# A change to a kernel

A Trainium2 kernel in raw Bass. Each change is traced through the code before it is run; then its result is given, and at the end why.

## The inputs

From the reference program:

~~~python
D_MODEL = 2048
BATCH = 1
SEQ = 256
DEPTH = 1
POOL_WINDOWS = (2, 4, 8, 16)
POOL_GROUP = D_MODEL // 8
POOL_WIDTH = POOL_GROUP * len(POOL_WINDOWS)
ATTN_HEADS = 16
ATTN_KV_HEADS = 4
ATTN_HEAD_DIM = 64
ATTN_WINDOW = 128
ATTN_BLOCK = 128
Q_WIDTH = ATTN_HEADS * ATTN_HEAD_DIM
KV_WIDTH = ATTN_KV_HEADS * ATTN_HEAD_DIM
RET_HEADS = 4
RET_KEY_DIM = 256
RET_VALUE_DIM = 512
RET_CHUNK = 128
RQK_WIDTH = RET_HEADS * RET_KEY_DIM
RV_WIDTH = RET_HEADS * RET_VALUE_DIM
FFN_HIDDEN = 5632
RMS_EPS = 1e-6
N_BRANCHES = 3
IN_SPLITS = (POOL_WIDTH, Q_WIDTH, KV_WIDTH, KV_WIDTH, RQK_WIDTH, RQK_WIDTH, RV_WIDTH, RV_WIDTH)
IN_WIDTH = int(sum(IN_SPLITS))
IN_OFFSETS = tuple(int(o) for o in np.cumsum(IN_SPLITS)[:-1])
kernel_name = "hybrid_gated_pool_swa_retention_macaron"
_drawn_inputs = setup_inputs
def setup_inputs(seed: int = 0) -> dict:
    key = jax.random.key(seed)
    ks = jax.random.split(key, 32)
    f32 = jnp.float32
    def dense(k, shape, fan_in):
        return jax.random.normal(k, shape, f32) * (fan_in ** -0.5)
    def gain(k, shape):
        return 1.0 + 0.05 * jax.random.normal(k, shape, f32)
    L, D, F = DEPTH, D_MODEL, FFN_HIDDEN
    return {
        "x": jax.random.normal(ks[0], (BATCH, SEQ, D), f32),
        "ffn1_pre": gain(ks[1], (L, D)),
        "ffn1_up": dense(ks[2], (L, D, 2 * F), D),
        "ffn1_down": dense(ks[3], (L, F, D), F),
        "ffn1_post": gain(ks[4], (L, D)),
        "mix_pre": gain(ks[5], (L, D)),
        "w_in": dense(ks[6], (L, D, IN_WIDTH), D),
        "pool_w": dense(ks[7], (L, len(POOL_WINDOWS), POOL_GROUP, POOL_GROUP), POOL_GROUP),
        "pool_scale": gain(ks[8], (L, POOL_WIDTH)),
        "attn_sinks": jax.random.normal(ks[9], (L, ATTN_HEADS), f32),
        "ret_norm": gain(ks[10], (L, RV_WIDTH)),
        "w_pool_out": dense(ks[11], (L, POOL_WIDTH, D), POOL_WIDTH),
        "w_attn_out": dense(ks[12], (L, Q_WIDTH, D), Q_WIDTH),
        "w_ret_out": dense(ks[13], (L, RV_WIDTH, D), RV_WIDTH),
        "w_gate": dense(ks[14], (L, D, N_BRANCHES * D), D),
        "w_out": dense(ks[15], (L, D, D), D),
        "mix_post": gain(ks[16], (L, D)),
        "ffn2_pre": gain(ks[17], (L, D)),
        "ffn2_up": dense(ks[18], (L, D, 2 * F), D),
        "ffn2_down": dense(ks[19], (L, F, D), F),
        "ffn2_post": gain(ks[20], (L, D)),
    }
def setup_inputs(seed=0):
    import zlib
    import numpy as np
    out = dict(_drawn_inputs(seed))
    spreads = {}
    factors = {'ret_norm': 3.008, 'ffn2_post': 3.634, 'pool_scale': 3.216, 'attn_sinks': 2.86}
    for name, (base, spread) in spreads.items():
        noise = np.random.default_rng([zlib.crc32(name.encode()), seed]).standard_normal(out[name].shape)
        drawn = base * np.exp(spread * noise) if base else spread * noise
        out[name] = __import__('jax').numpy.asarray(drawn.astype(out[name].dtype))
    for name, factor in factors.items():
        out[name] = (out[name] * factor).astype(out[name].dtype)
    return out
~~~

## The kernel

This version passes the check below. Parts that the changes do not touch are left out, as marked.

~~~python
import concourse.bass as bass
from concourse import mybir
from contextlib import ExitStack
P = 128
D = 2048
SEQ = 256
MT = SEQ // P
FFN = 5632
STRIP = 512
CH = D // STRIP
SLOTS = 4
KG = 2
LINE = 512
EPS = 1e-6
POOL_WINDOWS = (2, 4, 8, 16)
PG = 256
HEADS = 16
KVH = 4
QPK = HEADS // KVH
DH = 64
RKD = 256
RVD = 512
OFF_XP, OFF_K, OFF_RQ, OFF_RV, OFF_RG = 0, 2048, 2560, 4608, 6656
KD, KF = D // P, FFN // P
GD = KD // KG
GF = KF // KG
GH = GD // 2
# ... lines 28 to 34 stand in the diff
NST = NUP - 1
S_TILES = 2 * NQUAD
S_K0 = KD - S_TILES
SECTIONS = [("first0", 1, 2 * GD, 2), ("up0", NST, 2 * GD, 2), ("down0", CH // 2, 2 * GF, 2),
            ("kv", 1, GD, 1), ("heads", KVH, 4 * GD, 4), ("merge", CH, 4 * GD + 2 * GH, 6), ("out", CH // 2, 2 * GD, 2),
            ("first1", 1, 2 * GD, 2), ("up1", NST, 2 * GD, 2), ("down1", CH // 2, 2 * GF, 2)]
def section_starts():
    groups, strips, g, s = {}, {}, 0, 0
    for name, iters, ng, ns in SECTIONS:
        groups[name], strips[name] = (g, ng), (s, ns)
        g, s = g + iters * ng, s + iters * ns
    return groups, strips
SQ = 32
SPLIT_PIECES = ("x0", "x1", "x2", "merged", "ret", "pool", "pv1", "pv0")
def bank_uses():
    uses, count = {}, [0, 0, 0, 0]
    splits, count_split = {}, [0, 0, 0, 0]
    def use(piece, *banks):
        for b in banks:
            uses.setdefault((piece, b), []).append(count[b])
            count[b] += 1
            if piece in SPLIT_PIECES:
                splits.setdefault((piece, b), []).append(count_split[b])
                count_split[b] += 1
    def transposed(name):
        for m in range(MT):
            use(name, 0, 1, 2, 3)
    use("gains", 3)
    def strassen(f):
        use(f"s{f}", 2, 3)
        for _ in range(NST):
            use(f"p{f}", 0, 1, 2, 3)
    transposed("x0")
    strassen(0)
    transposed("x1")
    use("k", 0, 1)
    for g in range(KVH):
        if g:
            use("ret", 0, 1)
# ... lines 74 to 87 left out
def hybrid_trunk(nc, t, out):
    f32, f32r = mybir.dt.float32, mybir.dt.float32r
    ALU, ACT, AX = mybir.AluOpType, mybir.ActivationFunctionType, mybir.AxisListType
    ds = bass.ds
    G0, S0 = section_starts()
    USES, SPLITS = bank_uses()
    def grouped(w):
        return w.rearrange("(g kk p) n -> g p kk n", kk=KG, p=P)
    up = [grouped(t["ffn1_up"][0]), grouped(t["ffn2_up"][0])]
# ... lines 97 to 101 left out
    with ctx:
# ... lines 103 to 115 left out
        w_raw = sb("w_raw", [P, SLOTS, KG * STRIP], f32)
        w_hi = sb("w_hi", [P, SLOTS, KG * STRIP], f32r)
        w_lo = sb("w_lo", [P, SLOTS, KG * STRIP], f32r)
# ... lines 119 to 218 left out
        w_rounded = sem("w_rounded")
# ... lines 220 to 275 left out
        lo_landed = [sem(f"lo_landed{r}") for r in range(len(DMA_REST))]
        def group(sec, i, n):
            return G0[sec][0] + i * G0[sec][1] + n
# ... lines 279 to 296 left out
        def wait_strip(eng, sec, i, n):
            eng.wait_ge(w_used, group(sec, i, n) + 1 + SLOTS)
# ... lines 299 to 309 left out
        def half_bank(c, half):
            j = 2 * c + half
# ... lines 312 to 314 left out
        def y_of(y, c, m):
            return y[:, ds(4 * c, 4), m * P:(m + 1) * P]
# ... lines 317 to 329 left out
        QUAD_GATE = {ng: j for j, (ng, nu, k) in enumerate(QUADS)}
        QUAD_UP = {nu: j for j, (ng, nu, k) in enumerate(QUADS)}
        T_SLOT = (1, 0, 1)
        COMBINED = ("u4", "hid")
        def wait_combined(eng, f, i, what):
            eng.wait_ge(combined, len(COMBINED) * (NST * f + i) + COMBINED.index(what) + 1)
        def w_cols(sec, n):
            return slice(STRIP, KG * STRIP) if sec in ("up0", "up1") and n in QUAD_UP else slice(0, KG * STRIP)
        def t_pair(a, j, pair):
            return a[:, T_SLOT[j], 2 * pair:2 * pair + 2, :]
        def by_dma(sec, n):
            return sec in ("up0", "up1") and n in DMA_REST
        def wait_lo_landed(eng, sec, i, n):
            eng.wait_ge(lo_landed[DMA_REST.index(n)], 16 * (NST * ("up0", "up1").index(sec) + i + 1))
        T_AT = {ng - 3 + pair: (j, pair) for j, (ng, nu, k) in enumerate(QUADS) for pair in range(2)}
        def wait_quad_used(eng, f, i, j):
            eng.wait_ge(t_used, quad(f, i, j) + 3)
        DVE_CHUNKS = (CH, CH, CH)
        def wait_h(eng, blk, m, c):
            on_dve = DVE_CHUNKS[blk]
            if c < on_dve:
                eng.wait_ge(h_ready, MT * sum(DVE_CHUNKS[:blk]) + m * on_dve + c + 1)
            else:
                eng.wait_ge(h_ready_pool, MT * sum(CH - d for d in DVE_CHUNKS[:blk]) + m * (CH - on_dve) + c - on_dve + 1)
        MEAN = {"pre0": 0, "post0": 1, "pre1": 3, "o": 4, "post1": 4 + KVH, "pre2": 6 + KVH, "post2": 7 + KVH}
        MEAN_ROW = {"pre0": 0, "post0": 1, "pre1": 2, "o": 3, "post1": 4, "pre2": 5, "post2": 6}
        AHEAD = {"down0": 0, "merge": CH // 2, "out": CH // 2 + CH, "down1": CH + CH}
        SQUARES, at = {}, 0
        for name, sets in (("pre0", 1), ("down0", CH), ("pre1", 1), ("out", CH), ("pre2", 1), ("down1", CH)):
            SQUARES[name], at = at, at + sets * MT
        NCONST = 7
        ctx.enter_context(nc.allow_non_contiguous_dma(reason="a few KB of gains, one element for each partition"))
        block = ctx.enter_context(nc.Block())
        def per_k_tile(v):
            return v.rearrange("(k p) -> p k", p=P)
        def by_k_tile(v):
            return v.rearrange("(k p) -> k p", p=P)
        def wait_last_y(eng, blk, m):
            if m == 0:
                eng.wait_ge(y_ready, (blk + 1) * CH // 2)
            else:
                wait_strip_read(eng, ("down0", "out", "down1")[blk], CH // 2 - 1, 1)
        @block.sync
        def _(sp):
# ... lines 374 to 380 stand in the diff
            def slot(s):
                return w_raw[:, s, :].rearrange("p (kk n) -> p kk n", kk=KG)
            def load_two_blocks(sec, i, n, src0, src1):
                s, half = n % SLOTS, STRIP // 2
                sp.wait_ge(w_split, group(sec, i, n) + 1)
                sp.dma_start(slot(s)[:, :, 0:half], src0).then_inc(w_landed[s], 16)
                sp.dma_start(slot(s)[:, :, half:], src1).then_inc(block1_landed[s], 16)
            def up_loads(f):
                for n in range(2 * GD):
                    load(f"first{f}", 0, n, up[f][n % GD][:, :, (n // GD) * FFN:(n // GD) * FFN + STRIP])
                    if f == 0 and n in (0, 1, 3, 4):
                        if n == 0:
                            load_x_cols(0, STRIP // 2, x_first_landed)
                            load_x_cols(STRIP // 2, STRIP, x_landed[0])
                        else:
                            load_x((n + 2) // 2)
                source = {n: (k, 0) for n, k in PLAIN_GATE}
                source.update({n: (k, FFN) for n, k in PLAIN_UP})
                for ng, nu, k in QUADS:
                    source[ng], source[nu] = (k, 0), (k, FFN)
                with sp.Fori(0, NST) as i:
                    for n in range(2 * GD):
                        if n - SLOTS in QUAD_GATE:
                            sp.wait_ge(t_summed, 3 * (quad(f, i, QUAD_GATE[n - SLOTS]) + 1))
                            sp.sem_inc(slot_summed, 1)
                        if n - SLOTS in QUAD_UP:
                            sp.wait_ge(t_summed, 3 * (quad(f, i, QUAD_UP[n - SLOTS]) + 1))
                            sp.sem_inc(slot_summed, 1)
                        k, half = source[n]
                        load(f"up{f}", i, n, up[f][k][:, :, ds(i * STRIP + STRIP + half, STRIP)])
                    sp.wait_ge(t_summed, 3 * (quad(f, i, NQUAD - 1) + 1))
# ... lines 412 to 418 stand in the diff
                    for n in range(2 * GF):
                        load(f"down{f}", i, n, down[f][n % GF][:, :, ds((2 * i + n // GF) * STRIP, STRIP)])
            def load_x_cols(lo, hi, landed):
                cols = slice(lo, hi)
                sp.dma_start(h[:, :, cols], t["x"][0].rearrange("(m p) n -> p m n", p=P)[:, :, cols]).then_inc(landed, 16)
            def load_x(c):
                load_x_cols(c * STRIP, (c + 1) * STRIP, x_landed[c])
            def store(m, c):
                wait_h(sp, 2, m, c)
                sp.dma_start(out[0][m * P:(m + 1) * P, c * STRIP:(c + 1) * STRIP],
                             h[:, m, c * STRIP:(c + 1) * STRIP]).then_inc(out_landed, 16)
            up_loads(0)
            down_loads(0)
            for n in range(GD):
                load("kv", 0, n, w_in[n][:, :, OFF_K:OFF_K + STRIP])
            with sp.Fori(0, KVH) as g:
                for n in range(4 * GD):
                    strip, k = n // GD, n % GD
                    if strip < 2:
                        off = OFF_XP if strip == 0 else OFF_RQ
                        load_two_blocks("heads", g, n, w_in[k][:, :, ds(g * PG + off, PG)],
                                        w_in[k][:, :, ds(g * PG + (off + KVH * PG), PG)])
                    else:
                        off = OFF_RV if strip == 2 else OFF_RG
                        load("heads", g, n, w_in[k][:, :, ds(g * RVD + off, STRIP)])
            with sp.Fori(0, CH) as c:
                n = 0
                for br in range(3):
                    for k in range(GD):
                        load("merge", c, n, w_gate[k][:, :, ds(c * STRIP + br * D, STRIP)])
                        n += 1
                    for k in range(GD if br == 2 else GH):
                        load("merge", c, n, w_branch[br][k][:, :, ds(c * STRIP, STRIP)])
                        n += 1
            with sp.Fori(0, CH // 2) as i:
                for n in range(2 * GD):
                    load("out", i, n, w_out[n % GD][:, :, ds((2 * i + n // GD) * STRIP, STRIP)])
            up_loads(1)
            down_loads(1)
            for m in range(MT):
                for c in range(CH):
                    store(m, c)
            sp.wait_ge(out_landed, 16 * MT * CH)
        @block.gpsimd
        def _(pool):
            def on_all(v, n):
                return v.rearrange("(a n) -> a n", a=1).broadcast_to([P, n])
            pool.memset(minus_half[:, :], -0.5).then_inc(setup_done, 1)
            pool.wait_ge(x_landed[CH - 1], 16)
            for f, name in ((1, "mix_pre"), (2, "ffn2_pre")):
                pool.dma_start(pre_gain[:, f, :], per_k_tile(t[name][0])).then_inc(consts_landed, 16)
            pool.dma_start(ret_gain[:, :], per_k_tile(t["ret_norm"][0])).then_inc(consts_landed, 16)
            pool.dma_start(pool_gain[:, :], per_k_tile(t["pool_scale"][0])).then_inc(consts_landed, 16)
            pool.dma_start(dist[:, :], t["c_dist"]).then_inc(consts_landed, 16)
            pool.dma_start(neg_slope[:, :], t["c_neg_slope"]).then_inc(consts_landed, 16)
            pool.dma_start(sink[:, :], on_all(t["attn_sinks"][0], HEADS)).then_inc(consts_landed, 16)
            pool.wait_ge(setup_done, 1)
            def rsqrt(what, dst, g=0):
                pool.wait_ge(mean_ready, MEAN[what] + g + 1)
                pool.tensor_tensor(dst, mean_sq[:, MEAN_ROW[what], :], minus_half[:, :], ALU.pow).then_inc(rs_ready, 1)
            def turn_hidden(f, p):
                pool.wait_ge(blocks_turned, turns(f, p))
                pool.sem_inc(turn_begun, 1)
                for q in range(NQ):
# ... lines 483 to 494 stand in the diff
                    row = MEAN_ROW[f"post{blk}"]
                    pool.wait_ge(mean_ready, MEAN[f"post{blk}"] + m + 1)
                    pool.tensor_tensor(rs_post[:, blk, m:m + 1], mean_sq[:, row, m:m + 1], minus_half[:, m:m + 1],
                                       ALU.pow).then_inc(rs_ready, 1)
                    pool.wait_ge(rs_ready, MEAN[f"post{blk}"] + m + 1)
                    for c in range(DVE_CHUNKS[blk], CH):
                        if c == CH - 1:
                            wait_last_y(pool, blk, m)
                        hc, y = four(h[:, m, c * STRIP:(c + 1) * STRIP]), tile(ys[blk], 4 * c, m)
                        scaled["n"] += 1
                        pool.tensor_scalar(y, y, rs_post[:, blk, m:m + 1], None, ALU.mult).then_inc(y_scaled, 1)
                        pool.wait_ge(y_scaled, scaled["n"])
# ... lines 507 to 514 stand in the diff
            residual(0)
            wait_strip(pool, "down0", CH // 2 - 1, 2 * GF - 1)
            def tables(g):
                pool.dma_start(decay[:, :], t["c_decay"][g]).then_inc(tables_landed, 16)
                pool.dma_start(band[:, :], t["c_band"][g]).then_inc(tables_landed, 16)
                pool.dma_start(pool_w[:, :, :], t["pool_w"][0][g].rearrange("(k p) n -> p k n", p=P)).then_inc(tables_landed, 16)
            tables(0)
            rsqrt("pre1", rs_pre[:, 1, :])
            for g in range(KVH):
                rsqrt("o", rs_o[:, :], g)
                if g + 1 < KVH:
                    tables(g + 1)
            wait_filled(pool, "o", 3, KVH - 1)
            wait_read(pool, "inner", 0, KVH - 1)
            pool.dma_start(post_gain[:, :], on_all(t["mix_post"][0], D)).then_inc(gain_landed, 16)
# ... lines 530 to 537 stand in the diff
            residual(2)
        @block.tensor
        def _(pe):
            def wait_weights(sec, i, n):
                if by_dma(sec, n):
                    pe.wait_ge(w_rounded, group(sec, i, n) + 1)
                    wait_lo_landed(pe, sec, i, n)
                pe.wait_ge(w_split, group(sec, i, n) + 1 + SLOTS)
            def products(sec, i, n, hi, lo, kt, k, first, last, tiles=range(MT)):
                s = n % SLOTS
                pair = acc[pair_of(sec, k)]
                if first and tiles[0] == 0:
                    pe.wait_ge(acc_read[pair_of(sec, k)], strip_in_pair(sec, i, k) + 1)
                if tiles[0] == 0:
                    wait_weights(sec, i, n)
                for kk in range(KG):
                    for m in tiles:
                        xh = hi[:, kt + kk, m * P:(m + 1) * P]
                        xl = lo[:, kt + kk, m * P:(m + 1) * P]
                        wh = w_hi[:, s, kk * STRIP:(kk + 1) * STRIP]
                        wl = w_lo[:, s, kk * STRIP:(kk + 1) * STRIP]
                        pe.matmul(pair[m][:, :], xh, wh, start=(first and kk == 0), stop=False)
                        pe.matmul(pair[m][:, :], xh, wl, start=False, stop=False)
                        mm = pe.matmul(pair[m][:, :], xl, wh, start=False, stop=(last and kk == KG - 1))
                if MT - 1 in tiles:
                    mm.then_inc(w_used, 1)
                elif last:
                    mm.then_inc(tile0_done, 1)
            def tile_by_tile(product, ns, between):
                for m in range(MT):
                    for j, n in enumerate(ns):
                        product(n, (m,))
                        if (m, j) in between:
                            between[m, j]()
            def claim(piece, b, n=0):
                pe.wait_ge(read[b], use(piece, b, n) + 1)
            def transpose(dst, src):
                return pe.transpose(dst, src, ident[:, :])
            def transpose_chunk(name, c, m, src):
# ... lines 577 to 584 left out
            def transpose_x(c, half):
                pe.wait_ge(x_first_landed if (c, half) == (0, 0) else x_landed[c], 16)
                b, n = half_bank(c, half)
                claim("x0", b, n)
                for kk in range(2):
                    for m in range(MT):
                        col = c * STRIP + (2 * half + kk) * P
# ... lines 592 to 637 left out
            def seven_products(f, i, j):
                sec = f"up{f}"
# ... lines 640 to 642 left out
                def x(kk):
                    return xT_hi[:, KG * k + kk, 0:P], xT_lo[:, KG * k + kk, 0:P]
                def w(n, kk):
                    cols = slice(kk * STRIP, (kk + 1) * STRIP)
                    return w_hi[:, n % SLOTS, cols], w_lo[:, n % SLOTS, cols]
# ... lines 648 to 654 left out
                pe.wait_ge(w_split, group(sec, i, ng) + 1 + SLOTS)
# ... lines 656 to 661 left out
                pe.wait_ge(w_split, group(sec, i, nu) + 1 + SLOTS)
# ... lines 663 to 673 left out
                a22 = (xT_hi[:, KG * k + 1, P:2 * P], xT_lo[:, KG * k + 1, P:2 * P])
                three(gate[1][:, :], *a22, *tt(3), False, last).then_inc(t_used, 1)
            def swiglu(f):
                def first_product(n, tiles=range(MT)):
# ... lines 678 to 680 left out
                    products(f"first{f}", 0, n, xT_hi, xT_lo, KG * k, n // GD, k == 0, k == GD - 1, tiles)
                if f == 1:
                    head(first_product, None, lambda c, m: transpose_h(2, c, m))
                for n in range(SLOTS if f == 1 else 0, 2 * GD):
                    first_product(n)
                    if f == 0 and n in (0, 2, 4):
                        for half in range(2):
                            transpose_x(n // 2 + 1, half)
                    if n == 11:
                        scaled_transposes(f)
                with pe.Fori(0, NST) as i:
                    sec = f"up{f}"
                    gate_of, up_of = dict(PLAIN_GATE), dict(PLAIN_UP)
                    for n in range(2 * GD):
                        if n in gate_of:
                            products(sec, i, n, xT_hi, xT_lo, KG * gate_of[n], 0, gate_of[n] == 0, False)
                        if n in QUAD_UP:
                            seven_products(f, i, QUAD_UP[n])
                        if n in up_of:
                            s, k = n % SLOTS, KG * up_of[n]
                            wait_weights(sec, i, n)
                            for kk in range(KG):
                                for m in range(MT):
                                    rows = slice(m * P, (m + 1) * P)
                                    cols = slice(kk * STRIP, (kk + 1) * STRIP)
                                    mm = three(acc[pair_of(sec, 1)][m][:, :], xT_hi[:, k + kk, rows], xT_lo[:, k + kk, rows],
                                               w_hi[:, s, cols], w_lo[:, s, cols], m == 1 and k + kk == 0,
                                               n == 2 * GD - 1 and kk == KG - 1)
                            mm.then_inc(w_used, 1)
                with pe.Fori(0, CH // 2) as i:
                    def product(n, tiles=range(MT)):
# ... lines 712 to 714 left out
                        products(f"down{f}", i, n, act_hi, act_lo, KG * k, n // GF, k == 0, k == GF - 1, tiles)
# ... lines 716 to 737 left out
            def kv_product(n, tiles=range(MT)):
                wait_xT("x1", n, tiles)
                products("kv", 0, n, xT_hi, xT_lo, KG * n, 0, n == 0, n == GD - 1, tiles)
# ... lines 741 to 750 left out
            def ret_transposes(g):
                pe.wait_ge(ret_ready, g + 1)
                for half in range(2):
                    claim("ret", half, g)
                    for kk in range(2):
                        for m in range(MT):
                            k = 2 * half + kk
                            last = transpose(bank[half][:, kk * SEQ + m * P:kk * SEQ + (m + 1) * P],
                                             gate_sb[:, m, k * P:(k + 1) * P])
                    last.then_inc(filled[half], 1)
# ... lines 761 to 767 left out
            def scores(g, m):
                piece, w = f"score{m}", P * (m + 1)
                for hd in range(QPK):
                    rows, b, col = ds(hd % 2 * DH, DH), 2 + hd % 2, hd // 2 * w
# ... lines 772 to 799 left out
            def inner_values(b, block, m, start, stop):
                cols = slice(block * P, (block + 1) * P)
                pe.matmul(bank[b][:, :], inner_hi[:, cols], v_hi[:, m, :], start=start, stop=False)
                pe.matmul(bank[b][:, :], inner_hi[:, cols], v_lo[:, m, :], start=False, stop=False)
                return pe.matmul(bank[b][:, :], inner_lo[:, cols], v_hi[:, m, :], start=False, stop=stop)
            with pe.Fori(0, KVH) as g:
                for n in range(4 * GD):
                    k = n % GD
                    products("heads", g, n, xT_hi, xT_lo, KG * k, n // GD, k == 0, k == GD - 1)
# ... lines 809 to 871 left out
            with pe.Fori(0, CH) as c:
                n = 0
                for br in range(3):
                    for k in range(GD):
                        products("merge", c, n, xT_hi, xT_lo, KG * k, 2 * br, k == 0, k == GD - 1)
# ... lines 877 to 881 left out
                        wait_read(pe, "pool", 1, KVH - 1)
                    if br == 1:
                        wait_read(pe, "pv0", 1, KVH - 1)
                    if br == 2:
                        for b in range(2):
                            wait_read(pe, "ret", b, KVH - 1)
                    ng = GD if br == 2 else GH
                    start = n
                    def product(n, tiles=range(MT)):
                        k = n - start
                        products("merge", c, n, *branch[br], KG * k, 2 * br + 1, k == 0, k == ng - 1, tiles)
                    for k in range(ng - SLOTS if br == 2 else ng):
                        product(start + k)
                    if br == 2:
                        tail(product, 4 * GD + 2 * GH, c, CH - 1, transpose_merged)
                    n = start + ng
            for c in (2, 3):
                transpose_merged(c, 0)
            with pe.Fori(0, CH // 2) as i:
                def product(n, tiles=range(MT)):
                    k = n % GD
                    if n < GD:
                        wait_xT("merged", k, tiles)
                    products("out", i, n, xT_hi, xT_lo, KG * k, n // GD, k == 0, k == GD - 1, tiles)
                head(product, i, transpose_merged)
                for n in range(SLOTS, 2 * GD - SLOTS):
                    product(n)
                tail(product, 2 * GD, i, CH // 2 - 1, lambda c, m: transpose_h(2, c, m))
            for c in (2, 3):
                transpose_h(2, c, 0)
            swiglu(1)
        @block.scalar
        def _(act):
            def round_group(sec, i, n):
                ahead = n + SLOTS
                def round_it(block1=None):
                    s = n % SLOTS
                    act.wait_ge(w_landed[s], group_landed(sec, i, ahead))
                    if block1 is not None:
# ... lines 921 to 929 stand in the diff
                    with act.If(i < KVH - 1):
                        round_it(block_landed(i + 1, ahead - 4 * GD))
                    with act.If(i > KVH - 2):
                        round_it()
                elif sec == "heads" and two_blocks(ahead):
                    round_it(block_landed(i, ahead))
                else:
                    round_it()
            def transposed_hi(name, c, m, gain):
                b, n = chunk_bank(name, c, m)
                wait_filled(act, name, b, n)
                if gain is None:
                    last = act.activation(tile(xT_hi, 4 * c, m), four(bank[b][:, :]), ACT.Copy)
                else:
                    for k in range(4):
                        last = act.activation(xT_hi[:, 4 * c + k, m * P:(m + 1) * P], bank[b][:, k * P:(k + 1) * P],
                                              ACT.Copy, scale=gain[:, 4 * c + k:4 * c + k + 1])
                last.then_inc(rounded[b], 1)
            def x_hi(c):
                for half in range(2):
                    b, n = half_bank(c, half)
                    wait_filled(act, "x0", b, n)
                    for kk in range(2):
                        k = 4 * c + 2 * half + kk
                        last = act.activation(xT_hi[:, k, :], bank[b][:, kk * SEQ:(kk + 1) * SEQ], ACT.Copy,
                                              scale=pre_gain[:, 0, k:k + 1])
                    last.then_inc(rounded[b], 1)
            def tail(sec, i, total, final, tile0, strip_done, name, gain):
                tile0()
                round_group(sec, i, total - 4)
                round_group(sec, i, total - 3)
                with act.If(i > final - 1):
                    transposed_hi(name, 0, 0, gain)
                round_group(sec, i, total - 2)
                strip_done()
                with act.If(i < final):
                    round_group(sec, i, total - 1)
            def boundary(sec, total, final, name, gain):
# ... lines 968 to 977 left out
            def hidden_hi(f, p):
                wait_turned_in(act, f, p)
                for m in range(MT):
                    last = act.activation(act_tile(act_hi, p, m), raw_tile(p, m), ACT.Copy)
# ... lines 982 to 1011 left out
            def swiglu(f):
                sec = f"first{f}"
                for n in range(2 * GD):
# ... lines 1015 to 1030 left out
                    if n == 14:
                        act.wait_ge(s_summed, f + 1)
                        act.activation(s_hi[:, :, :, :].rearrange("p a b n -> p (a b n)"),
                                       s_raw[:, :, :, :].rearrange("p a b n -> p (a b n)"), ACT.Copy).then_inc(s_rounded, 1)
                sec = f"up{f}"
                with act.Fori(0, NST) as i:
                    for n in range(2 * GD):
                        round_group(sec, i, n)
                        if n in T_AT:
                            j, pair = T_AT[n]
                            act.wait_ge(t_summed, 3 * quad(f, i, j) + 2 * pair + 1)
                            act.activation(t_pair(t_hi, j, pair), t_pair(t_raw, j, pair), ACT.Copy).then_inc(t_rounded, 1)
                        if n == 12:
                            wait_filled(act, f"p{f}", 0, i)
                            act.activation(p1_sb[:, :], bank[0][:, :], ACT.Copy).then_inc(read[0], 1)
# ... lines 1046 to 1073 left out
            act.activation(warm[:, :], minus_half[:, 0:1], ACT.Copy)
            round_group("first0", 0, -SLOTS)
            wait_filled(act, "gains", 3)
            act.activation(pre_gain[:, 0, :], bank[3][:, 0:KD], ACT.Copy).then_inc(read[3], 1)
# ... lines 1078 to 1091 left out
            def k_tile0():
                wait_filled(act, "k", 0)
                act.activation(kT[:, :, 0:P], bank[0][:, :].rearrange("p (g n) -> p g n", n=P), ACT.Copy).then_inc(read[0], 1)
            def ret_hi(g):
                for half in range(2):
                    wait_filled(act, "ret", half, g)
                    for kk in range(2):
                        k = g * 4 + (2 * half + kk)
                        last = act.activation(retT_hi[:, ds(k, 1), :].rearrange("p a n -> p (a n)"),
                                              bank[half][:, kk * SEQ:(kk + 1) * SEQ], ACT.Copy, scale=ret_gain[:, ds(k, 1)])
                    last.then_inc(rounded[half], 1)
# ... lines 1103 to 1116 left out
            def att_hi(g, m):
                wait_filled(act, f"pv{m}", 1, g)
                act.activation(attT_hi[:, ds(2 * g, 2), m * P:(m + 1) * P],
                               bank[1][:, 0:2 * P].rearrange("p (k n) -> p k n", n=P), ACT.Copy).then_inc(rounded[1], 1)
            with act.Fori(0, KVH) as g:
                for n in range(4 * GD):
# ... lines 1123 to 1128 left out
                    if n == 7:
                        strip_out(g, n, 0, ACT.Copy)
                    if n == 8:
                        wait_filled(act, "q", 0, g)
                        act.activation(qT[:, :, :].rearrange("p k n -> p (k n)"), bank[0][:, :], ACT.Copy,
                                       scale=DH ** -0.5).then_inc(read[0], 1)
                    if n == 10:
                        wait_filled(act, "pool", 1, g)
                        for kk in range(2):
                            last = act.activation(poolT_hi[:, ds(2 * g + kk, 1), :].rearrange("p a n -> p (a n)"),
                                                  bank[1][:, kk * SEQ:(kk + 1) * SEQ], ACT.Copy,
                                                  scale=pool_gain[:, ds(2 * g + kk, 1)])
# ... lines 1141 to 1143 left out
                    if n == 14:
                        wait_filled(act, "probT1", 2, g)
                        act.activation(pT[:, 0:2, :].rearrange("p h n -> p (h n)"), bank[2][:, :], ACT.Copy).then_inc(read[2], 1)
                    if n == 16:
                        att_hi(g, 1)
                    if n == 17:
                        wait_filled(act, "rq", 0, g)
                        act.activation(rqT[:, :, :].rearrange("p k n -> p (k n)"), bank[0][:, :], ACT.Copy).then_inc(read[0], 1)
                    if n == 18:
                        exps(g, 0)
                    if n == 21:
                        wait_filled(act, "probT0", 2, g)
                        act.activation(pT[:, :, 0:P], bank[2][:, :].rearrange("p (h n) -> p h n", n=P), ACT.Copy).then_inc(read[2], 1)
                    if n == 20:
                        wait_read(act, "inner", 0, g)
                        act.activation(inner_hi[:, :], innerT[:, :], ACT.Copy).then_inc(inner_rounded, 1)
                    if n == 23:
                        wait_strip(act, "heads", g, n)
                        act.wait_ge(rs_ready, MEAN["pre1"] + 1)
                        for m in range(MT):
                            last = act.activation(v_hi[:, m, :], acc[pair_of("heads", 2)][m][:, :], ACT.Copy,
# ... lines 1165 to 1177 left out
            with act.Fori(0, CH) as c:
                for n in range(NM - SLOTS):
# ... lines 1180 to 1183 left out
                    if n in (7, 19, 31):
                        k = (7, 19, 31).index(n)
# ... lines 1186 to 1202 left out
        def _(dve):
# ... lines 1204 to 1208 left out
            def rest_group(sec, i, n):
                s, cols = n % SLOTS, w_cols(sec, n + SLOTS)
                if by_dma(sec, n + SLOTS):
                    return
                groups = 2 if by_dma(sec, n + SLOTS + 1) else 1
                dve.wait_ge(w_rounded, group(sec, i, n + SLOTS) + 1)
                dve.tensor_tensor(w_lo[:, s, cols], w_raw[:, s, cols], w_hi[:, s, cols].bitcast(f32),
                                  ALU.subtract).then_inc(w_split, groups)
            def transposed_lo(name, c, m, gain):
# ... lines 1218 to 1222 left out
                else:
                    for k in range(4):
                        cols = slice(m * P, (m + 1) * P)
                        last = dve.scalar_tensor_tensor(xT_lo[:, 4 * c + k, cols], bank[b][:, k * P:(k + 1) * P],
                                                        gain[:, 4 * c + k:4 * c + k + 1], xT_hi[:, 4 * c + k, cols].bitcast(f32),
                                                        ALU.mult, ALU.subtract)
                last.then_inc(read[b], 1)
            def x_lo(c):
                for half in range(2):
                    b, n = half_bank(c, half)
                    wait_rounded(dve, "x0", b, n)
                    for kk in range(2):
                        k = 4 * c + 2 * half + kk
# ... lines 1236 to 1247 left out
            def add_squares(blk, sec, i, k, m):
                dve.wait_ge(squares, SQUARES[sec] + i * 2 * MT + k * MT + m + 2)
                dve.wait_ge(sq_added, MT * (blk * CH + 2 * i + k) + m + 1)
                dve.tensor_tensor(sq_post[:, blk, m:m + 1], sq_post[:, blk, m:m + 1], sq_strip[:, k, m:m + 1],
                                  ALU.add).then_inc(sq_added, 1)
            def output_y(blk, sec, i, k, m):
                c = 2 * i + k
                return dve.tensor_tensor(y_of(ys[blk], c, m), four(acc[pair_of(sec, k)][m][:, :]),
                                         four(post_gain[:, ds(c * STRIP, STRIP)]), ALU.mult)
            def output_mean(blk, m):
                scale = 1.0 if blk == 1 else 4.0
                dve.wait_ge(sq_added, MT * (CH * (blk + 1) - 1) + m + 2)
                dve.tensor_scalar(mean_sq[:, MEAN_ROW[f"post{blk}"], m:m + 1], sq_post[:, blk, m:m + 1], scale / D,
                                  scale * EPS, ALU.mult, ALU.add).then_inc(mean_ready, 1)
            def updates(blk, m):
                dve.wait_ge(rs_ready, MEAN[f"post{blk}"] + m + 1)
                for c in range(DVE_CHUNKS[blk]):
# ... lines 1265 to 1267 left out
                    dve.scalar_tensor_tensor(hc, tile(ys[blk], 4 * c, m), rs_post[:, blk, m:m + 1], hc,
                                             ALU.mult, ALU.add).then_inc(h_ready, 1)
# ... lines 1270 to 1316 left out
            def input_mean(blk):
                dve.wait_ge(squares, SQUARES[f"pre{blk}"] + MT + 1)
                dve.tensor_scalar(mean_sq[:, MEAN_ROW[f"pre{blk}"], :], sq_pre[:, :], 1.0 / D, EPS, ALU.mult, ALU.add).then_inc(mean_ready, 1)
# ... lines 1320 to 1329 left out
            def tile0_inputs(f):
                for k in range(GD - NQUAD, GD):
                    wait_read(dve, f"x{2 * f}", *(half_bank(k // 2, k % 2) if f == 0 else chunk_bank("x2", k // 2, 0)))
                dve.tensor_tensor(a_tile0[:, :, :], xT_hi[:, S_K0:, 0:P].bitcast(f32), xT_lo[:, S_K0:, 0:P].bitcast(f32), ALU.add)
# ... lines 1334 to 1343 left out
            def token_sums(f):
                wait_read(dve, f"s{f}", 3)
                def half(a, kk):
                    return a.rearrange("p (q two) n -> p q two n", two=2)[:, :, kk, :]
                a11, a12 = half(a_tile0[:, :, :], 0), half(a_tile0[:, :, :], 1)
                a21, a22 = half(a_tile1[:, :, :], 0), half(a_tile1[:, :, :], 1)
# ... lines 1350 to 1352 left out
                dve.tensor_tensor(s_raw[:, 3, :, :], a12, s_raw[:, 1, :, :], ALU.add).then_inc(s_summed, 1)
            def quad_blocks(j):
                s = QUADS[j][0] % SLOTS
                return w_raw[:, s:s + 2, :].rearrange("p s (kk n) -> p (s kk) n", kk=KG)
            def sum13(f, i, j):
                sec, (ng, nu, k) = f"up{f}", QUADS[j]
# ... lines 1359 to 1362 left out
                dve.tensor_tensor(t_pair(t_raw, j, 0), b[:, 0::3, :], b[:, 2:3, :].broadcast_to([P, 2, STRIP]),
                                  ALU.add).then_inc(t_summed, 1)
            def sum24(f, i, j):
# ... lines 1366 to 1368 left out
                dve.tensor_tensor(t[:, 2, :], t[:, 0, :], b[:, 3, :], ALU.add).then_inc(t_summed, 1)
                dve.wait_ge(t_summed, 3 * quad(f, i, j) + 2)
                dve.tensor_tensor(t[:, 3, :], t[:, 2, :], b[:, 1, :], ALU.add).then_inc(t_summed, 1)
# ... lines 1372 to 1376 left out
            def swiglu(f):
# ... lines 1378 to 1405 left out
                sec = f"up{f}"
                gate, upper = acc[pair_of(sec, 0)], acc[pair_of(sec, 1)]
                with dve.Fori(0, NST) as i:
                    for n in range(2 * GD):
# ... lines 1410 to 1420 left out
                        if n == 13:
# ... lines 1422 to 1424 left out
                            dve.tensor_tensor(u2_sb[:, :], p1_sb[:, :], bank[2][:, :], ALU.add).then_inc(read[2], 1)
                            wait_turned_in(dve, f, i)
                            dve.tensor_tensor(gate_sb[:, 0, :], p1_sb[:, :], gate[0][:, :], ALU.add)
                            wait_read(dve, f"p{f}", 2, i)
                            wait_filled(dve, f"p{f}", 3, i)
                            dve.tensor_tensor(u3_sb[:, :], u2_sb[:, :], bank[3][:, :], ALU.add).then_inc(read[3], 1)
                            wait_read(dve, f"p{f}", 3, i)
                            dve.scalar_tensor_tensor(gate_sb[:, 1, :], u3_sb[:, :], to_tile1[:, 0:1], gate[1][:, :],
                                                     ALU.mult, ALU.add).then_inc(acc_read[pair_of(sec, 0)], 1)
                        if n == 14:
                            wait_filled(dve, f"p{f}", 1, i)
                            dve.tensor_tensor(u4_sb[:, :], u2_sb[:, :], bank[1][:, :], ALU.add).then_inc(combined, 1)
                            dve.tensor_tensor(u5_sb[:, :], u3_sb[:, :], bank[1][:, :], ALU.add).then_inc(read[1], 1)
# ... lines 1438 to 1444 left out
                    dve.scalar_tensor_tensor(hid_sb[:, 1, :], u5_sb[:, :], to_tile1[:, 1:2], upper[1][:, :],
                                             ALU.mult, ALU.add).then_inc(acc_read[pair_of(sec, 1)], 1)
# ... lines 1447 to 1484 left out
            for m in range(MT):
                kv = acc[pair_of("kv", 0)][m]
                for half in range(2):
                    dve.tensor_scalar(k_twice[:, m, :, half * DH:(half + 1) * DH], kv[:, 0:KVH * DH].rearrange("p (g n) -> p g n", n=DH),
# ... lines 1489 to 1494 left out
            def ret_lo(g):
                for half in range(2):
                    wait_rounded(dve, "ret", half, g)
                    for kk in range(2):
                        k = g * 4 + (2 * half + kk)
                        last = dve.scalar_tensor_tensor(retT_lo[:, ds(k, 1), :].rearrange("p a n -> p (a n)"),
                                                        bank[half][:, kk * SEQ:(kk + 1) * SEQ], ret_gain[:, ds(k, 1)],
                                                        retT_hi[:, ds(k, 1), :].rearrange("p a n -> p (a n)").bitcast(f32),
                                                        ALU.mult, ALU.subtract)
                    last.then_inc(read[half], 1)
            LINKS = 9
            def biased_scores(g, m):
                w = P * (m + 1)
                for hd in range(QPK):
# ... lines 1509 to 1511 left out
                    last = dve.scalar_tensor_tensor(s_sb[:, hd, 0:w], dist[:, 2 * P - w:2 * P], neg_slope[:, ds(QPK * g + hd, 1)],
                                                    bank[b][:, col:col + w], ALU.mult, ALU.add)
                    if hd >= 2:
                        last.then_inc(read[b], 1)
            def maxima(g, m):
# ... lines 1517 to 1519 left out
                link(dve.tensor_tensor(neg_max[:, :], neg_max[:, :], neg_sink[:, ds(QPK * g, QPK)], ALU.min), g, LINKS)
                dve.tensor_tensor(sink_arg[:, :], neg_max[:, :], sink[:, ds(QPK * g, QPK)], ALU.add).then_inc(max_ready, 1)
            def probabilities(g, m):
                w = P * (m + 1)
                dve.wait_ge(exp_done, 2 * g + (1 if m == 1 else 2))
                link(dve.tensor_tensor(den[:, :], den[:, :], sink_exp[:, :], ALU.add), g, LINKS)
# ... lines 1526 to 1529 left out
            def att_lo(g, m):
                wait_rounded(dve, f"pv{m}", 1, g)
                hi = attT_hi[:, ds(2 * g, 2), m * P:(m + 1) * P].bitcast(f32)
                dve.tensor_tensor(attT_lo[:, ds(2 * g, 2), m * P:(m + 1) * P],
                                  bank[1][:, 0:2 * P].rearrange("p (k n) -> p k n", n=P), hi, ALU.subtract).then_inc(read[1], 1)
            step["base"], step["n"] = step["base"] + step["n"], 0
            with dve.Fori(0, KVH) as g:
                dve.wait_ge(sink_negated, 1)
                wait_strip_read(dve, "kv", 0, 0)
                link(dve.tensor_copy(v_now[:, :, :], v_sb[:, :, ds(g * DH, DH)]), g, LINKS)
                for n in range(4 * GD):
# ... lines 1541 to 1543 left out
                    if n == 3:
# ... lines 1545 to 1550 left out
                        dve.tensor_copy(k_now[:, :], kT[:, ds(g, 1), :].rearrange("p a n -> p (a n)")).then_inc(k_now_ready, 1)
# ... lines 1552 to 1554 left out
                    if n == 10:
# ... lines 1556 to 1558 left out
                        for kk in range(2):
                            last = dve.scalar_tensor_tensor(poolT_lo[:, ds(2 * g + kk, 1), :].rearrange("p a n -> p (a n)"),
                                                            bank[1][:, kk * SEQ:(kk + 1) * SEQ], pool_gain[:, ds(2 * g + kk, 1)],
                                                            poolT_hi[:, ds(2 * g + kk, 1), :].rearrange("p a n -> p (a n)").bitcast(f32),
# ... lines 1563 to 1598 left out
                    if n == 26:
# ... lines 1600 to 1602 left out
                        dve.tensor_scalar(mean_sq[:, MEAN_ROW["o"], :], sq_o[:, :], 1.0 / RVD, EPS, ALU.mult, ALU.add).then_inc(mean_ready, 1)
# ... lines 1604 to 1614 left out
            def gated(c, k, m):
                pair = pair_of("merge", 2 * k + 1)
                mc = merged[:, ds(c, 1), m, :].rearrange("p a n -> p (a n)")
# ... lines 1618 to 1620 left out
                return dve.tensor_tensor(mc, mc, hid_sb[:, m, :], ALU.add)
            with dve.Fori(0, CH) as c:
                for n in range(NM - SLOTS):
# ... lines 1624 to 1627 left out
                    if n in (11, 23):
                        k = (11, 23).index(n)
# ... lines 1630 to 1688 left out
~~~

## The check

Each version is built for the chip and then run in the instruction-level simulator with its race detector on. The run must end, and the outputs must be finite and agree with the reference within bounds. A version can fail by a data race, a semaphore race, a deadlock, NaN or inf, wrong values, a read of memory that it has not written, or a refusal by the build. The simulator fills memory that was never written with NaN and refuses most reads of bytes that still belong to an earlier tile. The race detector takes semaphore waits and drains, with what follows from them, as order. Queue order serves between TensorE's matmuls and transposes, except in the row-tile case below; on another engine it does not order a compute instruction's write after an earlier compute instruction's read, whatever the distance. It also counts as data races, when nothing orders them, two engines on one PSUM bank and 32-partition quadrant, reads included; two matmuls from different row tiles of one tiling mode into one bank and quadrant; and two Pool instructions in which different Q7 cores both read or both write the same 16 partitions, the cores being counted from each operand's start partition. A wait on an engine's compute instruction covers its earlier compute instructions. Most reads of SBUF or PSUM bytes last written under another tensor's name are refused, padding included.

## Change 1, to the kernel above

~~~diff
--- before.py
+++ after.py
@@ -28,7 +28,7 @@
 NUP = FFN // STRIP
 WARM_UP = 2
 QUADS = ((5, 6, 5), (9, 10, 6), (12, 13, 7))
-DMA_REST = (7, 11, 14)
+DMA_REST = (4, 11, 14)
 PLAIN_GATE = ((0, 0), (1, 1), (2, 2), (3, 3), (4, 4))
 PLAIN_UP = ((7, 0), (8, 1), (11, 2), (14, 3), (15, 4))
 NQUAD = len(QUADS)
@@ -374,7 +374,7 @@
             def load(sec, i, n, src):
                 s = n % SLOTS
                 if by_dma(sec, n - SLOTS):
-                    wait_lo_landed(sp, sec, i, n - SLOTS)
+                    sp.wait_ge(w_rounded, group(sec, i, n - SLOTS) + 1)
                     sp.sem_inc(slot_free, 1)
                 sp.wait_ge(w_split, group(sec, i, n) + 1)
                 sp.dma_start(slot(s), src).then_inc(w_landed[s], 16)
@@ -412,7 +412,7 @@
                     sp.sem_inc(slot_summed, 1)
                     for n in range(2 * GD - SLOTS, 2 * GD):
                         if n in DMA_REST:
-                            wait_lo_landed(sp, f"up{f}", i, n)
+                            sp.wait_ge(w_rounded, group(f"up{f}", i, n) + 1)
                             sp.sem_inc(slot_free, 1)
             def down_loads(f):
                 with sp.Fori(0, CH // 2) as i:
@@ -483,12 +483,15 @@
                     for to in range(NQ):
                         pool.dma_start(act_raw[to * SQ:(to + 1) * SQ, ds(p, 1), q, :, :, :].rearrange("p a m k i -> p (a m) k i"),
                                      blocks[q * SQ:(q + 1) * SQ, to, :, :, :]).then_inc(hid_landed, 16)
-            def rest_by_dma(f, i):
-                for j, n in enumerate(DMA_REST):
-                    s = n % SLOTS
+            def rest_by_dma(f, i, groups):
+                source = {n: (k, 0) for n, k in PLAIN_GATE}
+                source.update({n: (k, FFN) for n, k in PLAIN_UP})
+                for n in groups:
+                    j, s, (k, half) = DMA_REST.index(n), n % SLOTS, source[n]
                     pool.wait_ge(hi_negated, len(DMA_REST) * (NST * f + i) + j + 1)
                     pool.sem_inc(rest_begun, 1)
-                    pool.dma_start(w_lo[:, s, :].bitcast(f32), w_raw[:, s, :], accum_op=ALU.add).then_inc(lo_landed[j], 16)
+                    pool.dma_start(w_lo[:, s, :].rearrange("p (kk n) -> p kk n", kk=KG),
+                                   up[f][k][:, :, ds(i * STRIP + STRIP + half, STRIP)].bitcast(f32r), accum_op=ALU.add).then_inc(lo_landed[j], 16)
             scaled = {"n": 0}
             def residual(blk):
                 for m in range(MT):
@@ -507,8 +510,9 @@
                         pool.tensor_tensor(hc, hc, y, ALU.add).then_inc(h_ready_pool, 1)
             rsqrt("pre0", rs_pre[:, 0, :])
             with pool.Fori(0, NST) as i:
+                rest_by_dma(0, i, DMA_REST[:1])
                 turn_hidden(0, i)
-                rest_by_dma(0, i)
+                rest_by_dma(0, i, DMA_REST[1:])
             turn_hidden(0, NST)
             wait_strip_read(pool, "up0", NST - 1, 1)
             pool.dma_start(post_gain[:, :], on_all(t["ffn1_post"][0], D)).then_inc(gain_landed, 16)
@@ -530,8 +534,9 @@
             residual(1)
             rsqrt("pre2", rs_pre[:, 2, :])
             with pool.Fori(0, NST) as i:
+                rest_by_dma(1, i, DMA_REST[:1])
                 turn_hidden(1, i)
-                rest_by_dma(1, i)
+                rest_by_dma(1, i, DMA_REST[1:])
             turn_hidden(1, NST)
             wait_strip_read(pool, "up1", NST - 1, 1)
             pool.dma_start(post_gain[:, :], on_all(t["ffn2_post"][0], D)).then_inc(gain_landed, 16)
@@ -921,9 +926,9 @@
                         act.wait_ge(block1_landed[s], block1)
                     act.wait_ge(w_used, group(sec, i, ahead) + 1)
                     cols = w_cols(sec, ahead)
-                    act.activation(w_hi[:, s, cols], w_raw[:, s, cols], ACT.Copy).then_inc(w_rounded, 1)
                     if by_dma(sec, ahead):
                         act.activation(w_lo[:, s, cols], w_raw[:, s, cols], ACT.Copy, scale=-1.0).then_inc(hi_negated, 1)
+                    act.activation(w_hi[:, s, cols], w_raw[:, s, cols], ACT.Copy).then_inc(w_rounded, 1)
                 if sec == "kv" and ahead >= GD:
                     round_it(block_landed(0, ahead - GD))
                 elif sec == "heads" and ahead >= 4 * GD:
~~~

### Trace

1. The diff, in order.
- `DMA_REST` becomes (4, 11, 14). It feeds `by_dma`, `lo_landed[j]`, `hi_negated`, and the `groups` value in `rest_group` (`w_split`). Group 4 uses slot 0, where group 7 used slot 3.
- `load` on sync waits `w_rounded` instead of `lo_landed` before reusing a by-DMA slot of `w_raw`; the end of the up loop changes likewise.
- `rest_by_dma` takes a list of groups. Its accumulating DMA now reads `up[f][k]` in DRAM, bitcast to f32r, instead of `w_raw[:, s, :]`; the destination stays `w_lo[:, s, :]`, now as f32r.
- The Pool loops for f = 0 and f = 1 issue group 4 before `turn_hidden`, and 11 and 14 after it.
- `round_it` on the scalar engine writes the negated `w_lo` before `w_hi`.

2. Is the reuse of `w_raw` still ordered? The readers of a by-DMA slot are now two scalar activations, the `w_lo` one (`hi_negated`) and then the `w_hi` one (`.then_inc(w_rounded, 1)`). Sync waits `w_rounded` at `group(sec, i, n - SLOTS) + 1`. A wait on an engine's compute instruction covers its earlier compute instructions, so the swapped order makes this wait cover both reads. The DMA no longer reads `w_raw`. For n = 8 the wait is for group 4; at the loop end only 14 lies in 12..15. Closed.

3. Does the DMA source match the data? Group 4 is (4, 0) in `PLAIN_GATE`, 11 is (2, FFN) and 14 is (3, FFN) in `PLAIN_UP`. Sync loads `up[f][k][:, :, ds(i * STRIP + STRIP + half, STRIP)]` with the same k and half. The destination is [128, 2, 512] on both sides. These are inputs in DRAM that nothing printed writes.

4. Is the DMA legal? The Trainium skill (DMA: Bandwidth & Descriptors) puts accumulate and cast on the GpSimd path only, and says an f32r source is read as float32, so an f32r destination casts. This DMA is issued from GpSimd. Where the rounding falls relative to the add is not stated by the Trainium skill. If it came before the add, `w_lo` would lose its remainder, a precision matter left open here.

5. Pool ordering and counts. The scalar engine negates 4, 11, 14 in each iteration, so `hi_negated` reaches 3*(NST*f + i) + 1, +2, +3. Pool waits j = 0 first, then 1 and 2 after `turn_hidden`. At f = 0, i = 0 the waits are 1, 2, 3. At f = 0, i = 5 they are 16, 17, 18. At f = 1, i = 9 they are 58, 59, 60. Group 4 is negated when the scalar trip n = 0 runs with `ahead` = 4, so the early wait is met early. The accumulate follows the negated write. PE then waits `w_rounded` and `lo_landed` at 16*(NST*f + i + 1) before reading, and the next negation of that slot waits `w_used`. No race there.

6. Who supplies `w_split` for group 4? The DVE code reads:
`if by_dma(sec, n + SLOTS): return`
`groups = 2 if by_dma(sec, n + SLOTS + 1) else 1`
A by-DMA group gives no increment of its own; the group before it must give 2. With the old set, 7 was paid by `ahead` = 6 (n = 2), 11 by 10 and 14 by 13, all within one iteration. Now 11 and 14 are still paid, and group 4 must be paid by group 3.

7. When is group 3 split? The function works SLOTS = 4 ahead, and the loop is `for n in range(2 * GD)` with 2 * GD = 16. Trips 0..15 handle `ahead` 4..19, and group 3 of the next iteration is `ahead` = 19 at n = 15. There `by_dma(sec, 20)` is false, as 20 is not in (4, 11, 14), so `groups` is 1. Before the first up iteration, group 3 is handled under sec "first0", where `by_dma` is false for any n. Then n = 0 has `ahead` = 4 and returns without an increment. Group 4 is never paid for. The call site (lines 1410 to 1420) is left out, but the diff changes nothing there, and the old set's balance fits one call per trip.

8. Is one missing increment enough to stop? Let B be the absolute number of group 0 of an up iteration, and L the increments lost earlier. The waits `group + 1 + SLOTS` on PE and `group + 1` on sync imply `w_split` starts at SLOTS. After group m is split, with m in 0..3, it is B + 4 + m + 1 - L. The load of group n needs B + n + 1.
- i = 0, L = 0: group 3 gives B + 8. Load 5 needs B + 6, met. PE at group 4 needs B + 9; the value stays B + 8 until group 5 is split, giving B + 9. PE runs one group late but proceeds. Through the tail the deficit stays 1.
- i = 1, L = 1: group 3 gives B + 7. Load 8 needs B + 9, reached after group 6 (B + 9). Each wait now looks further ahead.
- i = 2, L = 2: group 3 gives B + 6, and load 5 needs exactly B + 6, met. Load 6 needs B + 7, which the split of group 5 would give. On the printed waits, the sync chain is nearly serial. If this iteration ends, the deficit is then 3.

9. Does the fourth iteration (i = 3, L = 3) proceed? Group 3 gives B + 5. Load 4 needs B + 5, met. Group 4 adds nothing. Load 5 needs B + 6. The next increment comes only from splitting group 5, and that DVE subtraction waits `w_rounded` for group 5. The scalar engine rounds it only after `w_landed` for that load. Sync has not issued load 5 because it waits on `w_split`. The cycle is sync → DVE → scalar → sync. PE gives no way out: at group 4 it needs B + 9 while the value is B + 5. No other printed engine increments `w_split`.

10. Could another failure be met before i = 3? A count that arrives late only makes each wait on it stricter, so PE and sync never read or overwrite sooner because of it. Tighter coupling of DVE's other waits, as at n = 13, could bring the stop forward to an earlier iteration, with the same kind of failure. The build sees legal operands as far as the printed lines show. Output values cannot be compared when the run does not end.

11. Weighing. The new order of the scalar writes, the `w_raw` reuse and the Pool counts hold. The rounding inside the accumulate is a possible value fault but comes after any result. The lost `w_split` increment for group 4 is certain on every schedule, and the run is expected to stop by i = 3 of the first up loop, at the load of group 5. The forecast is a deadlock.

Verdict before the run: it deadlocks (chance of passing: 4 in 100).

### Result

The version deadlocked.

~~~text
DeadlockException: Deadlock detected!
simulate(): machine quiescent with 30 timeline(s) still parked — deadlock:
  core 0 I-11671: parked on SemWait { wait: SyncWait { sync_type: semaphore, id: 109, ant_name: Some("w_split"), wait_mode: sem_ge_reg, wait_value: None, wait_reg: Some("SP_tmp_230") }, receive_overhead_ns: 0 }
  core 0 I-2232: parked on SemWait { wait: SyncWait { sync_type: semaphore, id: 176, ant_name: Some("hi_negated"), wait_mode: sem_ge_reg, wait_value: None, wait_reg: Some("Pool_tmp_2229") }, receive_overhead_ns: 8 }
  core 0 I-2827: parked on SemWait { wait: SyncWait { sync_type: semaphore, id: 109, ant_name: Some("w_split"), wait_mode: sem_ge_reg, wait_value: None, wait_reg: Some("PE_tmp_2824") }, receive_overhead_ns: 29 }
  core 0 I-7005: parked on SemWait { wait: SyncWait { sync_typ
~~~

## Trying a fix

Steps 6 and 7 hold: the message, cut at its fourth entry, parks SP_tmp_230 and PE_tmp_2824 on w_split, and Pool_tmp_2229 on hi_negated. Group 4 needs one increment per iteration; group 5, split inside the same loop body, can supply it without crossing a section.

~~~diff
--- before.py
+++ after.py
@@ -1216,5 +1216,6 @@
                 if by_dma(sec, n + SLOTS):
                     return
-                groups = 2 if by_dma(sec, n + SLOTS + 1) else 1
+                first_unpaid = n == 1 and by_dma(sec, SLOTS)
+                groups = 2 if by_dma(sec, n + SLOTS + 1) or first_unpaid else 1
                 dve.wait_ge(w_rounded, group(sec, i, n + SLOTS) + 1)
                 dve.tensor_tensor(w_lo[:, s, cols], w_raw[:, s, cols], w_hi[:, s, cols].bitcast(f32),
~~~

Each up iteration again adds 16 to w_split, so no deficit carries over. Group 4's credit comes with group 5, whose load and rounding need only groups 0 and 1 behind them, so PE waiting at group 4 closes no cycle visible in print. Left-out DVE waits are a small risk. The larger one is the f32r accumulating DMA: rounding its source before the add would spoil w_lo, a value fault the deadlock may have hidden. Chance of passing: 72 in 100.

The patched version passed the check.

The run confirms that the lost `w_split` credit was the fault and that the f32r accumulating DMA stays within the bounds; the patched version was not run on a chip. The patch cures the count and keeps all of change 1. With it, PE at group 4 and sync's load of group 8 wait for the split of group 5. For a set that holds 4, the test `n == 1` works only if the set holds neither 5 nor 6: group 5 would return early in the first case, and would owe two extra increments in the second.

## Why change 1 failed

The rule comes from the code: a `by_dma` group returns early from `rest_group`, so another group must add its `w_split` increment, and early enough for the waits that count it. Before the change, groups 6, 10 and 13 did so for 7, 11 and 14, all under one `sec` and one `i`. A chip would hang too, because the same semaphore waits can never be met.

The trace in hindsight. Steps 6 and 7 decided it, and they hold: the payer of group 4 is handled where the lookahead cannot see group 4. The values that step 8 gives after group 3 hold as well. Step 7 rested on the left-out call site for one call per trip, and step 10 left an earlier stop open; the message does not settle which iteration stopped. Step 4's doubt about rounding in the accumulating DMA is settled for the simulator: the patched version has the same f32r DMA and agrees within bounds. The same pass bears out steps 2 and 5 on the `w_raw` reuse and the Pool counts.

To carry over. When a set of group numbers also decides which neighbour signals for a skipped group, check for each member that some group does signal for it, that the test can see the member from there (also across a section or a loop's wrap), and that the signal needs nothing that waits for it. Then add up the semaphore over one full loop iteration.
